# A change to a kernel

A Trainium2 kernel in raw Bass. Each change is traced through the code before it is run; then its result is given, and at the end why.

## The inputs

From the reference program:

~~~python
D_MODEL = 1024
BATCH = 1
SEQ = 512
DEPTH = 2
MEM_LEN = 256
ROPE_THETA = 10000.0
EPS = 1e-6
Q_BLOCK = 128
MAX_POS_OFFSET = 4096
DIFF_HEADS = 8
DIFF_HEAD_DIM = 64
DIFF_V_DIM = 2 * DIFF_HEAD_DIM
DIFF_QK_W = DIFF_HEADS * 2 * DIFF_HEAD_DIM
DIFF_V_W = DIFF_HEADS * DIFF_V_DIM
MLA_HEADS = 8
MLA_Q_LORA = 384
MLA_KV_LORA = 256
MLA_NOPE_DIM = 64
MLA_ROPE_DIM = 32
MLA_V_DIM = 64
MLA_QK_DIM = MLA_NOPE_DIM + MLA_ROPE_DIM
MLA_V_W = MLA_HEADS * MLA_V_DIM
CROSS_HEADS = 4
CROSS_HEAD_DIM = 128
CROSS_W = CROSS_HEADS * CROSS_HEAD_DIM
N_BRANCHES = 3
D_FF = 4 * D_MODEL
IN_SIZES = (DIFF_QK_W, DIFF_QK_W, DIFF_V_W, MLA_Q_LORA, MLA_KV_LORA + MLA_ROPE_DIM, CROSS_W, N_BRANCHES * D_MODEL)
IN_WIDTH = sum(IN_SIZES)
DEPTH_2 = 1
SSM_INNER = D_MODEL
SSM_HEAD_DIM = 64
SSM_HEADS = SSM_INNER // SSM_HEAD_DIM
SSM_GROUPS = 2
SSM_STATE = 128
SSM_CONV = 5
SSM_CHUNK = 128
SSM_CONV_DIM = SSM_INNER + 2 * SSM_GROUPS * SSM_STATE
RWKV_DIM = D_MODEL // 2
RWKV_HEAD_DIM = 64
def setup_inputs(seed=0):
    out = dict(first_inputs(seed))
    for name, value in second_inputs(seed + 1).items():
        if name != "x":
            out[name + "_2"] = value
    return out
def setup_inputs(seed=0):
    import zlib
    import numpy as np
    out = dict(_drawn_inputs(seed))
    spreads = {}
    factors = {'g_mix': 4.432,
     'b_gate': 8.0,
     'diff_q_gain': 8.0,
     'diff_k_gain': 7.803,
     'diff_lambda': 3.395,
     'diff_out_gain': 7.355,
     'mla_qa_gain': 8.0,
     'mla_kva_gain': 8.0,
     'mla_q_gain': 8.0,
     'mla_k_gain': 8.0,
     'mem_gain': 8.0,
     'cross_q_gain': 8.0,
     'cross_k_gain': 8.0,
     'g_mlp': 2.686,
     'ssm_conv_b_2': 14.863,
     'ssm_d_2': 46.119,
     'ssm_norm_w_2': 17.463,
     'rwkv_w_up_2': 3.852,
     'rwkv_a0_2': 4.105,
     'rwkv_a_up_2': 6.58,
     'rwkv_k_k_2': 183.653,
     'rwkv_k_a_2': 3.062,
     'rwkv_ln_w_2': 35.291,
     'rwkv_ln_b_2': 64.0,
     'hgrn_norm_w_2': 32.038,
     'ssm_dt_bias_2': 22.16,
     'ssm_a_log_2': 23.888,
     'rwkv_r_k_2': 7.155,
     'norm2_w_2': 8.0}
    for name, (base, spread) in spreads.items():
        noise = np.random.default_rng([zlib.crc32(name.encode()), seed]).standard_normal(out[name].shape)
        drawn = base * np.exp(spread * noise) if base else spread * noise
        out[name] = __import__('jax').numpy.asarray(drawn.astype(out[name].dtype))
    for name, factor in factors.items():
        out[name] = (out[name] * factor).astype(out[name].dtype)
    return out
~~~

## The kernel

This version passes the check below. Parts that the changes do not touch are left out, as marked.

~~~python
import math
import numpy as np
import concourse.bass as bass
from concourse import mybir
F32 = mybir.dt.float32
F32R = mybir.dt.float32r
I32 = mybir.dt.int32
U32 = mybir.dt.uint32
ALU = mybir.AluOpType
ACT = mybir.ActivationFunctionType
AX = mybir.AxisListType
P = 128
BANK = 512
D = 1024
S = 512
KD = D // P
NT = S // P
# ... lines 18 to 21 left out
DH, DD, DV = 8, 64, 128
# ... lines 23 to 31 left out
SH, SP_, SG, SN = 16, 64, 2, 128
# ... lines 33 to 35 left out
RC = 64
# ... lines 37 to 64 left out
        self.told, self.seen, self.end = {}, {}, None
    def wait_ge(self, *what):
        if what not in self.c.values:
            assert self.c.counting, what
            return
        sem, value = self.c.values[what]
        if value > self.seen.get(sem.name, 0):
            self.e.wait_ge(sem, value)
            self.seen[sem.name] = value
    def wait_all(self, marks):
        for mark in marks:
            self.wait_ge(*mark)
    def tell(self, name, *key, by=1):
        self.told[name] = self.told.get(name, 0) + by
        mark = (self.c.semaphore(f"{self.name}_{name}"), self.told[name])
        assert not self.c.counting or (name, *key) not in self.c.values, (name, key)
        self.c.values[(name, *key)] = mark
        if by == 1:
            self.end = mark
        return mark[0], by
    def frees(self, *key):
        sem, value = self.c.values[("emptied", *key)]
        self.end = (sem, value)
        return sem, 1
    def step(self):
        self.told["step"] = self.told.get("step", 0) + 1
        self.end = (self.c.semaphore(f"{self.name}_step"), self.told["step"])
        return self.end[0], 1
    def settle(self):
        sem, value = self.end or (self.c.semaphore(f"{self.name}_step"), 0)
        if value > self.seen.get(sem.name, 0):
            self.e.wait_ge(sem, value)
            self.seen[sem.name] = value
    def stamp(self, name):
        self.c.values[(self.name + " at", name)] = self.end
def all_at(name):
    return [("pe at", name), ("act at", name), ("dve at", name)]
class Chip:
# ... lines 103 to 114 left out
        self.pe, self.ac, self.ve, self.gp, self.sp = (
            Lane(self, name, Counting() if counting else engine) for name, engine in
            (("pe", nc.tensor), ("act", nc.scalar), ("dve", nc.vector), ("pool", nc.gpsimd), ("sp", nc.sync)))
        self.fillings, self.last_freed = [0] * 8, [(freed, 0) for freed in self.bank_freed]
        self.turns = dict.fromkeys(self.rings, 0)
        self.slots = {}
# ... lines 121 to 125 left out
    def sb(self, name, shape, dt=F32):
# ... lines 127 to 134 left out
        for n, bank in enumerate(banks):
# ... lines 136 to 139 left out
        for bank in banks:
# ... lines 141 to 144 left out
        self.slots[key] = self.banks[bank]
        self.hand_out(key, bank)
        return self.banks[bank]
    def fill_two(self, *key, ring):
        low, high = sorted(self.next_of(ring) for _ in range(2))
        self.slots[key] = self.psum[:, low * BANK:(high + 1) * BANK].rearrange("p (b s) -> p b s", b=high - low + 1)[:, 0::high - low, :]
# ... lines 151 to 182 left out
    def beside(self, stage, start, end, later=0):
# ... lines 184 to 208 left out
class Stream:
# ... lines 210 to 220 left out
        before = [self.holder[b] for b in mine if self.holder[b] is not None]
# ... lines 222 to 234 left out
    def tokens(self, src):
        n, units = src.shape[1], []
        for r in range(0, src.shape[0], 2 * P):
            rows = src[r:min(r + 2 * P, src.shape[0]), :]
# ... lines 239 to 248 left out
    def low(self, u):
# ... lines 250 to 253 left out
        ac, c = self.c.ac, self.c
# ... lines 255 to 259 left out
        ve, c = self.c.ve, self.c
# ... lines 261 to 356 left out
    def done(self, t=None):
        return [("emptied", self.tag, j) for j in (range(self.tiles) if t is None else (t,))]
# ... lines 359 to 385 left out
        for f, u, cols, ready, chunks, first, final, done in self.steps():
# ... lines 387 to 404 left out
        for f, u, _, _, _, first, _, done in self.steps():
# ... lines 406 to 411 left out
        for f, u, _, _, _, first, _, done in self.steps():
# ... lines 413 to 418 left out
        for f, u, _, _, _, first, _, done in self.steps():
# ... lines 420 to 425 left out
    def __init__(self, c, dst, free=(), by="both"):
        self.c, self.dst, self.free, self.by = c, dst, free, by
# ... lines 428 to 431 left out
        ac = self.c.ac
# ... lines 433 to 438 left out
        ve = self.c.ve
# ... lines 440 to 446 left out
        self.c, self.dst, self.after = c, dst, after
    def dve(self, t, key, got):
        ve, dst = self.c.ve, self.dst(t)
# ... lines 450 to 454 left out
class Turn(Stage):
# ... lines 456 to 458 left out
        self.ready, self.free, self.scale, self.pair, self.ring, self.by = ready, free, scale, pair, ring, by
# ... lines 460 to 465 left out
    def pe_one(self, j):
        c, pe = self.c, self.c.pe
        pe.wait_all(self.ready)
        bank = c.fill(self.tag, j, ring=self.ring)
        at = 0
        for src in self.src(j):
            rows, m = src.shape[0], src.shape[-1]
# ... lines 473 to 475 left out
    def act_one(self, j):
        ac, got = self.c.ac, self.got(j)
        scale = self.scale(j) if callable(self.scale) else self.scale
        scale = 1.0 if scale is None else scale
# ... lines 480 to 488 left out
    def dve_one(self, j):
        ve, got = self.c.ve, self.got(j)
        scale = self.scale(j) if callable(self.scale) else self.scale
# ... lines 492 to 519 left out
    def done(self):
        return [("emptied", self.tag, j) for j in range(self.n)]
class Root:
    def __init__(self, c, tag, sums, n, eps=EPS, bank=None, halves=None):
        self.c, self.tag, self.sums, self.n, self.eps, self.bank, self.halves = c, tag, sums, n, eps, bank, halves
    def dve(self):
        c, ve, cols = self.c, self.c.ve, self.sums.shape[-1]
        y, t = c.roots[:, 0:cols], c.roots[:, 64:64 + cols]
        bits = y.bitcast(I32)
# ... lines 529 to 541 left out
        for out, half, more in ((y, 0.703952253, 0.703952253 * 2.38924456), (self.sums, 0.5, 1.5)):
# ... lines 543 to 550 left out
class Norm(Stage):
    def __init__(self, c, tag, x, x_ready, gain, gain_ready, xT, xn, sums, free, tiles=NT, ring="work", squared=False, eps=EPS):
        self.c, self.tag, self.x, self.x_ready = c, tag, x, x_ready
        self.xn, self.sums, self.free, self.tiles = xn, sums, free, tiles
        self.squared = squared
        self.root = Root(c, tag, sums[:, 0:tiles], D, eps)
        self.turn = Turn(c, tag, KD, lambda k: [xn[:, t, k * P:(k + 1) * P] for t in range(tiles)],
                         lambda k: tuple(part[k][:, 0:tiles * P] for part in xT),
                         ready=[("row_normed", tag, t) for t in range(tiles)], free=[*free, *gain_ready],
                         scale=lambda k: gain[:, k:k + 1], pair=True, ring=ring)
# ... lines 561 to 565 left out
    def act(self):
        ac = self.c.ac
# ... lines 568 to 574 left out
        for t in range(1, self.tiles, 2):
            ac.wait_ge("inverse_root", self.tag)
            ac.wait_ge("row_squares", self.tag, t)
            ac.e.activation(self.xn[:, t, :], self.x[:, t, :], ACT.Copy,
                            scale=self.sums[:, t:t + 1]).then_inc(*ac.tell("row_normed_act", self.tag, t))
# ... lines 580 to 583 left out
        ve = self.c.ve
# ... lines 585 to 594 left out
    def done(self):
        return self.turn.done()
def tile_times(start, each, last, early=False):
    end = start + each * NT
# ... lines 599 to 601 left out
class TileNorm(Stage):
# ... lines 603 to 607 left out
    def __init__(self, c, tag, x_ready, gain, gain_in, dumps, xg, free, cells_free, store=None, ring="work", pairs=False, early=False):
        self.order, self.together = (self.IN_PAIRS, 2) if pairs else (self.EARLY if early else self.ORDER, 1)
        self.c, self.tag, self.x_ready, self.gain, self.gain_in = c, tag, x_ready, gain, gain_in
        self.dumps, self.xg, self.free, self.cells_free, self.store, self.ring = dumps, xg, free, cells_free, store, ring
        self.sums = [c.tile_sums[:, h * NT:(h + 1) * NT] for h in range(2)]
        self.roots = {t: Root(c, f"{tag} {t}", self.sums[0][:, t:t + self.together], D, halves=[x[:, t:t + self.together] for x in self.sums])
                      for t in range(0, NT, self.together)}
# ... lines 615 to 641 left out
        c, ac = self.c, self.c.ac
# ... lines 643 to 658 left out
        c, ve = self.c, self.c.ve
# ... lines 660 to 684 left out
    def done(self, t=None):
        return [("emptied", self.tag, j, g) for j in (range(NT) if t is None else (t,)) for g in range(2)]
    def x_gone(self):
# ... lines 688 to 716 left out
        c, ac = self.c, self.c.ac
# ... lines 718 to 724 left out
        c, ac = self.c, self.c.ac
# ... lines 726 to 730 left out
        c, ac = self.c, self.c.ac
# ... lines 732 to 754 left out
        ve, xg = self.c.ve, self.halves(self.xg[:, t, :])[g]
# ... lines 756 to 759 left out
        c, ve = self.c, self.c.ve
# ... lines 761 to 766 left out
        c, ve = self.c, self.c.ve
# ... lines 768 to 803 left out
        self.roots = [Root(c, f"final {t}", self.sums[0][:, t:t + 1], D, halves=[x[:, t:t + 1] for x in self.sums]) for t in range(NT)]
    def act(self):
        c, ac = self.c, self.c.ac
# ... lines 807 to 815 left out
        c, ve = self.c, self.c.ve
# ... lines 817 to 831 left out
    def __init__(self, c, tag, x, heads, dim, sums, ready, free, angles=None, before=None):
        self.c, self.tag, self.x, self.heads, self.dim, self.ready, self.free = c, tag, x, heads, dim, ready, free
        self.angles, self.before = angles, before
# ... lines 835 to 841 left out
        ac = self.c.ac
# ... lines 843 to 855 left out
        ve = self.c.ve
# ... lines 857 to 859 left out
        ve, shape = self.c.ve, [P, self.heads, self.dim]
# ... lines 861 to 889 left out
    def done(self):
        return [("rotated" if self.angles else "head_normed", self.tag, t) for t in range(self.tiles)]
def rotate_some(c, x, out, cos, sin, heads):
    ve, shape, w = c.ve, [P, heads, MR], heads * MR
# ... lines 894 to 903 left out
        self.c, self.tag, self.src, self.dst, self.angles, self.ready, self.free = c, tag, src, dst, angles, ready, free
    def dve(self):
        ve = self.c.ve
# ... lines 907 to 912 left out
    def done(self):
        return [("shared_key", self.tag, NT - 1)]
class LatentNorm(Stage):
    def __init__(self, c, tag, x, width, sums, ready, free):
        self.c, self.tag, self.x, self.width, self.sums, self.ready, self.free = c, tag, x, width, sums, ready, free
# ... lines 918 to 920 left out
        c, ac = self.c, self.c.ac
# ... lines 922 to 932 left out
        ve = self.c.ve
# ... lines 934 to 942 left out
    def done(self):
        return [("latent_normed", self.tag, t) for t in range(NT)]
class Attention(Stage):
    def __init__(self, c, tag, units, out, ready, free):
        self.c, self.tag, self.units, self.out, self.ready, self.free = c, tag, units, out, ready, free
# ... lines 948 to 980 left out
    def act(self):
        c, ac = self.c, self.c.ac
        for n in range(self.n):
            if self.unit(n - 4):
# ... lines 985 to 989 left out
                ac.e.activation(dst, c.slots[(self.tag, "values", m)][:, 0:dst.shape[-1]], ACT.Copy,
                                scale=self.stat(m)[:, 3:4]).then_inc(*ac.frees(self.tag, "values", m))
# ... lines 992 to 1009 left out
    def dve(self):
        c, ve = self.c, self.c.ve
        ve.wait_ge("causal_in")
        for n in range(self.n):
            if self.unit(n - 1):
                m, st, got = n - 1, self.stat(n - 1), self.got(n - 1)
                ve.wait_ge("filled", self.tag, "scores", m)
                if self.unit(m)[3]:
                    own = got[:, self.keys(m) - P:self.keys(m)]
# ... lines 1019 to 1028 left out
    def done(self):
        return [("emptied", self.tag, "values", m) for m in range(max(0, len(self.units) - 4), len(self.units))]
class DifferenceAttention(Stage):
    def __init__(self, c, tag, units, out, minus_lambda, ready, free):
        self.c, self.tag, self.units, self.out, self.minus_lambda, self.ready, self.free = c, tag, units, out, minus_lambda, ready, free
# ... lines 1034 to 1044 left out
    def scores_pe(self, n):
        c, pe = self.c, self.c.pe
        if self.unit(n):
# ... lines 1048 to 1050 left out
            for j in range(2):
                rows = slice(j * DD, (j + 1) * DD)
# ... lines 1053 to 1076 left out
        c, ac = self.c, self.c.ac
# ... lines 1078 to 1099 left out
        c, ve = self.c, self.c.ve
# ... lines 1101 to 1128 left out
    def done(self):
        return [("emptied", self.tag, "values", m) for m in range(max(0, len(self.units) - 4), len(self.units))]
class GateSink(Sink):
    def __init__(self, c, tag, half_bias, left, free):
        self.c, self.tag, self.half_bias, self.left, self.free = c, tag, half_bias, left, free
    def act(self, f, key, got):
        ac = self.c.ac
# ... lines 1136 to 1148 left out
        self.c, self.tag, self.gate_tag, self.merged, self.adds, self.tanh, self.free = c, tag, gate_tag, merged, adds, tanh, free
# ... lines 1150 to 1152 left out
        ve, g, dst = self.c.ve, self.c.gate[f % 2], self.merged[f]
# ... lines 1154 to 1185 left out
    def done(self):
        return [self.left(f) for f in range(KD)]
# ... lines 1188 to 1190 left out
        self.c, self.tag, self.merged, self.parts, self.scale, self.ready, self.free = c, tag, merged, parts, scale, ready, free
    def act(self):
        ac = self.c.ac
# ... lines 1194 to 1199 left out
        ve = self.c.ve
# ... lines 1201 to 1209 left out
        self.c, self.tag, self.uT, self.free, self.gate_free = c, tag, uT, free, gate_free
    def act(self, f, key, got):
        ac, y = self.c.ac, self.c.gate[f % 2]
# ... lines 1213 to 1222 left out
        ve, y = self.c.ve, self.c.gate[f % 2]
# ... lines 1224 to 1240 left out
        before, left = x_before, {0: free, 1: free}
# ... lines 1242 to 1264 left out
        self.c, self.kh, self.vh, self.free = c, kh, vh, free
    def act(self, t, key, got):
        ac = self.c.ac
# ... lines 1268 to 1301 left out
        c, ve, t_ = self.t.c, self.t.c.ve, self.t
# ... lines 1303 to 1310 left out
        for n, shift in enumerate((0.0, 0.25)):
# ... lines 1312 to 1323 left out
        ve, t_ = self.t.c.ve, self.t
# ... lines 1325 to 1402 left out
class Layer1:
    def __init__(self, c, l, plan, start, x_marks, hT_free, norm_times):
# ... lines 1405 to 1435 left out
        cell, X, M, A, B, C, E, S = c.cell, *(c.places[name] for name in "XMABCES")
# ... lines 1437 to 1457 left out
        normed, x_gone = norm.done(), norm.x_gone()
# ... lines 1459 to 1652 left out
class Constants2(Stage):
# ... lines 1654 to 1711 left out
    def dve(self):
# ... lines 1713 to 1726 left out
        ve.e.tensor_tensor(self.lb, e, e, ALU.subtract).then_inc(*ve.step())
# ... lines 1728 to 1736 left out
class Staging:
# ... lines 1738 to 1742 left out
    def cell(self, *key):
        return self.cells[self.slots[key] % len(self.cells)]
# ... lines 1745 to 1747 left out
    def store(self, dst, *key):
        sp = self.c.sp
        sp.wait_ge("staged", *key)
        name = f"kept{self.slots[key] % len(self.cells)}"
        sp.e.dma_start(dst, self.cell(*key)[:, 0:dst.shape[-1]]).then_inc(*sp.tell(name, *key, by=16))
        self.c.values[("kept", *key)] = self.c.values[(name, *key)]
class KeptOut(Sink):
# ... lines 1755 to 1758 left out
    def act(self, f, key, got):
# ... lines 1760 to 1763 left out
        scale = 0.5 if func == ACT.Tanh else 1.0
        if self.how == "silu":
            ac.e.activation(self.staging.cell(self.tag, f), got, func, scale=scale).then_inc(*ac.tell("tanh", *key))
        else:
            ac.e.activation(self.staging.cell(self.tag, f), got, func, scale=scale).then_inc(*ac.frees(*key))
# ... lines 1769 to 1777 left out
class Fetch(Stage):
    n = 1
    def __init__(self, c, tag, pairs, ready):
        self.c, self.tag, self.pairs, self.ready = c, tag, pairs, ready
    def sp(self):
        sp, name = self.c.sp, f"fetched {self.tag}"
        sp.wait_all(self.ready)
        for n, (dst, src) in enumerate(self.pairs):
            sp.e.dma_start(dst, src).then_inc(*sp.tell(name, n, by=16))
        self.c.values[("in", self.tag)] = self.c.values[(name, len(self.pairs) - 1)]
        yield
class HeadRoots:
    def __init__(self, c, tag, squares, squared, heads, ones, sums, turned, n, eps, ring, free, chosen, fetched):
        self.c, self.tag, self.squares, self.squared, self.heads, self.ones = c, tag, squares, squared, heads, ones
# ... lines 1792 to 1797 stand in the diff
            pe.wait_all(self.squared(f))
        bank = c.fill(self.tag, "sums", ring=self.ring)
        for t in range(NT):
            for f in range(4):
                at = t * self.all + f * heads
                mm = pe.e.matmul(bank[:, at:at + heads], lhsT=self.squares[f][:, t * P:(t + 1) * P], rhs=self.ones, start=True, stop=True)
        mm.then_inc(*pe.tell("filled", self.tag, "sums"))
    def pe_turn(self):
        c, pe = self.c, self.c.pe
        pe.wait_ge("inverse_root", self.tag)
        bank = c.fill(self.tag, "turn", ring=self.ring)
# ... lines 1809 to 1825 stand in the diff
def rounds(*parts):
    parts = list(parts)
    while parts:
        for part in list(parts):
            try:
# ... lines 1831 to 1834 left out
def scan_resets(ve, mask, size):
    ve.e.memset(mask, 1.0).then_inc(*ve.step())
    ve.settle()
    ve.e.memset(mask.rearrange("p (n s) -> p n s", s=size)[:, :, 0:1], 0.0).then_inc(*ve.step())
    ve.settle()
class Convolution(Sink):
# ... lines 1841 to 1864 left out
    def act(self, f, key, got):
# ... lines 1866 to 1871 left out
        ac.e.activation(x[:, 2:S + 2], got, ACT.Copy).then_inc(*ac.frees(*key))
# ... lines 1873 to 1900 left out
    def done(self):
        return [*self.turn.done(), ("conv_done", 10), ("conv_done", 11)]
# ... lines 1903 to 1948 left out
    def done(self):
        return [("emptied", "dt turn")]
class StateSpace(Stage):
    def __init__(self, c, k, w, norm, free):
        self.c, self.k, self.free = c, k, free
        A = c.arena
# ... lines 1955 to 1964 left out
        rows = dts[0:2 * SH, 3 * P:7 * P]
# ... lines 1966 to 1969 left out
        M, E, Z = c.places["M"][0], c.places["E"][0], c.places["S"][0]
# ... lines 1971 to 2233 left out
class DeltaRule(Stage):
# ... lines 2235 to 2237 left out
    def __init__(self, c, k, ready):
        self.c, self.k, self.ready = c, k, ready
        self.two, self.spare = {}, []
        A = c.arena
# ... lines 2242 to 2274 left out
    def crossing(self, name, n, d, *terms, start=True):
# ... lines 2276 to 2278 left out
        for f in (0, 2, 1, 3):
            for k, (lhsT, rhs) in enumerate(terms):
                for rows in range(2):
                    own, other = (slice(x % 2 * RC, (x % 2 + 1) * RC) for x in (rows, rows + f // 2))
# ... lines 2283 to 2287 left out
    def both_lows(self, n, d, lhsT, rhs):
        pe, two = self.c.pe, self.two_banks("low", n, d)
        for f, swap in ((0, 0), (2, 1), (1, 0), (3, 1), (2, 0), (3, 0)):
            bank, at = (two[1], f - 2) if swap else (two[0], f)
            for rows in range(2):
                own, other = (slice(x % 2 * RC, (x % 2 + 1) * RC) for x in (rows, rows + swap))
# ... lines 2294 to 2297 left out
    def thirds(self, name, n, d, lhsT, rhs):
        pe, two = self.c.pe, self.two_banks(name, n, d)
        for f in (0, 2, 1, 3):
            for rows in range(2):
                own, other = (slice(x % 2 * RC, (x % 2 + 1) * RC) for x in (rows, rows + f // 2))
# ... lines 2303 to 2313 left out
    def swapping(self, key, lhsT, rhs):
        c, pe = self.c, self.c.pe
        two = self.two_banks(*key)
        for f in (0, 2, 1, 3):
            for rows in range(2):
                own, other = (slice(x % 2 * RC, (x % 2 + 1) * RC) for x in (rows, rows + f // 2))
# ... lines 2320 to 2643 left out
class KeyLengths(Stage):
    n = 5
    def __init__(self, c, k, rule, squares, turned, chosen, fetched, xs_read, free):
        self.c, self.k, self.rule, self.squares, self.xs_read, self.free = c, k, rule, squares, xs_read, free
        self.roots = HeadRoots(c, "key length", squares, lambda f: [("key_squares", f)], 2, k.block64[:, ::RC], c.sums[:, 32:64], turned, 1, 1e-12,
                               "work", free, chosen, fetched)
    def pe(self):
        yield
        yield
        self.roots.pe_sums()
        yield
        self.roots.pe_turn()
        yield
        yield
    def act(self):
        yield
        yield
        yield
        self.roots.act_turn()
        yield
        yield
    def dve(self):
        ve, k, rule = self.c.ve, self.k, self.rule
        ve.wait_ge("in", "rule keys")
        ve.wait_all(self.xs_read)
        ve.wait_all(self.free)
        for f in range(4):
            ve.e.tensor_scalar(rule.kk[:, f, :], rule.key[:, f, :], k.v["rwkv_k_k_2"][:, f:f + 1], None, ALU.mult).then_inc(*ve.tell("keys", f))
        yield
# ... lines 2673 to 2681 stand in the diff
    n = 8
    def __init__(self, c, k, rule, lengths, low, a_up, w_up, more, mask, fetched, free):
        self.c, self.k, self.rule, self.roots, self.low, self.a_up, self.w_up, self.mask = c, k, rule, lengths.roots, low, a_up, w_up, mask
        self.more, self.fetched, self.free = more, fetched, free
    def pe(self):
        c, pe, low = self.c, self.c.pe, self.low
        self.roots.ring = "scans"
        pe.wait_all(self.fetched)
        pe.wait_ge("low_tanh")
        for f in range(4):
            fs = slice(f * P, (f + 1) * P)
            for d, up in enumerate((self.a_up, self.w_up)):
                bank = c.fill("log decay", f, d, ring="scans")
                pe.e.matmul(bank[:, :], lhsT=up[0:RW, fs], rhs=low[0:RW, :], start=True, stop=True).then_inc(*pe.tell("filled", "log decay", f, d))
            bank = c.fill("rate", f, ring="scans")
            pe.e.matmul(bank[:, :], lhsT=self.a_up[RW:P, fs], rhs=low[RW:P, :], start=True, stop=True).then_inc(*pe.tell("filled", "rate", f))
# ... lines 2698 to 2702 left out
    def act(self):
        c, ac, k, rule = self.c, self.c.ac, self.k, self.rule
        ac.wait_all(self.fetched)
        ac.wait_all(self.free)
        ac.e.activation(self.low[0:RW, :], self.low[0:RW, :], ACT.Tanh).then_inc(*ac.tell("low_tanh"))
# ... lines 2708 to 2720 left out
    def dve(self):
        c, ve, k, rule = self.c, self.c.ve, self.k, self.rule
# ... lines 2723 to 2725 left out
        for f in range(4):
            ve.wait_ge("filled", "key length", "spread", f)
            ve.e.tensor_tensor(rule.kk[:, f, :], rule.kk[:, f, :], self.roots.spread(f)[:, :], ALU.mult).then_inc(*ve.frees("key length", "spread", f))
            ve.wait_ge("emptied", "rate", f)
            u = self.more[f % 2]
            ve.e.tensor_scalar(u, rule.b[:, f, :], -1.0, k.v["rwkv_k_a_2"][:, f:f + 1], ALU.add, ALU.mult).then_inc(*ve.step())
            ve.settle()
            ve.e.tensor_tensor(rule.b[:, f, :], rule.b[:, f, :], rule.kk[:, f, :], ALU.mult).then_inc(*ve.step())
            ve.e.scalar_tensor_tensor(rule.key[:, f, :], u, 1.0, rule.key[:, f, :], ALU.add, ALU.mult).then_inc(*ve.step())
            yield
        for f in range(4):
            for d in range(2):
# ... lines 2738 to 2740 left out
                ve.e.tensor_tensor_scan(w, self.mask, w, 0.0, ALU.mult, ALU.add).then_inc(*ve.step())
# ... lines 2742 to 2744 left out
class DeltaNorm(Stage):
# ... lines 2746 to 2751 left out
    def pe(self):
        c, pe, rule = self.c, self.c.pe, self.rule
        pe.wait_all(self.free)
        for f in range(4):
            bank = c.fill("head mean", f, ring="scans")
            pe.e.matmul(bank[:, :], lhsT=self.k.block64, rhs=rule.yT[:, f, :], start=True, stop=True).then_inc(*pe.tell("filled", "head mean", f))
# ... lines 2758 to 2769 left out
        for f in range(4):
            self.roots.pe_spread(f)
            bank = c.fill("rwkv g", f, ring="scans")
            pe.e.matmul(bank[:, :], lhsT=self.gu[:, f * P:(f + 1) * P], rhs=self.gd, start=True, stop=True).then_inc(*pe.tell("filled", "rwkv g", f))
# ... lines 2774 to 2777 left out
    def act(self):
        c, ac, rule = self.c, self.c.ac, self.rule
        ac.wait_all(self.fetched)
        ac.e.activation(self.gd, self.gd, ACT.Sigmoid).then_inc(*ac.tell("gate_low"))
# ... lines 2782 to 2787 left out
        for f in range(4):
            ac.wait_ge("rwkv_out", f)
            ac.wait_all(self.free)
            ac.e.activation(self.parts[0][f], rule.yT[:, f, :], ACT.Copy).then_inc(*ac.tell("rwkv_high", f))
# ... lines 2792 to 2794 left out
    def dve(self):
        c, ve, k, rule = self.c, self.c.ve, self.k, self.rule
# ... lines 2797 to 2801 left out
        for f in range(4):
            y = rule.yT[:, f, :]
            ve.wait_ge("filled", "head mean", f)
            ve.e.scalar_tensor_tensor(y, c.slots[("head mean", f)][:, :], -1.0 / RC, y, ALU.mult, ALU.add).then_inc(*ve.frees("head mean", f))
            ve.settle()
            ve.e.tensor_tensor(self.t1[f], y, y, ALU.mult).then_inc(*ve.tell("head_squares2", f))
        yield
# ... lines 2809 to 2817 stand in the diff
            y = rule.yT[:, f, :]
            ve.wait_ge("filled", "head variance", "spread", f)
            ve.e.tensor_tensor(y, y, self.roots.spread(f)[:, :], ALU.mult).then_inc(*ve.frees("head variance", "spread", f))
            ve.settle()
            ve.e.scalar_tensor_tensor(y, y, k.v["rwkv_ln_w_2"][:, f:f + 1], self.t0[f], ALU.mult, ALU.add).then_inc(*ve.step())
# ... lines 2823 to 2828 left out
        for f in range(4):
            ve.wait_ge("rwkv_high", f)
            ve.e.tensor_tensor(self.parts[1][f], rule.yT[:, f, :], self.parts[0][f].bitcast(F32), ALU.subtract).then_inc(*ve.tell("rwkv_low", f))
# ... lines 2832 to 2834 left out
class GatedRecurrence(Stage):
# ... lines 2836 to 2873 left out
    def scores_pe(self):
# ... lines 2875 to 2877 left out
        pe.wait_all(self.fetched)
# ... lines 2879 to 3021 left out
    def scan_dve(self, d):
        c, ve, u = self.c, self.c.ve, self.own[d]
        s3 = self.heads(u["S"])
        for n in range(NT):
# ... lines 3026 to 3028 left out
            if d == 0 or n:
                got = self.heads(c.slots[("hgrn y", d, n)][:, :])
                ve.wait_ge("filled", "hgrn y", d, n)
                if (d, n) in ((0, 2), (1, 2), (1, 3)):
                    ve.wait_ge("emptied", "hgrn y", 1 - d, NT - 1 - n)
                    ve.e.tensor_tensor(self.o[:, :, tok], self.o[:, :, tok], got, ALU.add).then_inc(*ve.frees("hgrn y", d, n))
                else:
                    ve.e.tensor_copy(self.o[:, :, tok], got).then_inc(*ve.frees("hgrn y", d, n))
            yield
            if n < NT - 1:
                if n:
                    ve.wait_ge("filled", "hgrn y", d, n)
# ... lines 3041 to 3044 left out
                ve.wait_ge("filled", "hgrn state", d, n)
                if n:
                    ve.e.tensor_tensor(u["S"], u["S"], c.slots[("hgrn state", d, n)][:, :], ALU.add).then_inc(*ve.frees("hgrn state", d, n))
                else:
                    ve.e.tensor_copy(u["S"], c.slots[("hgrn state", d, n)][:, :]).then_inc(*ve.frees("hgrn state", d, n))
# ... lines 3050 to 3066 left out
class RecurrenceNorm(Stage):
# ... lines 3068 to 3083 left out
    def act(self):
# ... lines 3085 to 3089 left out
        for h in range(HH):
# ... lines 3091 to 3093 left out
            ac.e.activation(self.parts[0][h], self.rule.o[:, h, :], ACT.Copy).then_inc(*ac.tell("hgrn_high", h))
        yield
        yield
    def dve(self):
        c, ve, k, o = self.c, self.c.ve, self.k, self.rule.o
# ... lines 3099 to 3107 stand in the diff
            y = o[:, h, :]
            ve.wait_ge("filled", "hgrn norm", "spread", h)
            ve.e.tensor_tensor(y, y, self.roots.spread(h)[:, :], ALU.mult).then_inc(*ve.frees("hgrn norm", "spread", h))
            ve.settle()
            ve.e.scalar_tensor_tensor(y, y, k.v["hgrn_norm_w_2"][:, h:h + 1], self.g[:, h, :], ALU.mult,
                                      ALU.mult).then_inc(*ve.tell("hgrn_y", h))
            yield
        for h in range(HH):
            ve.wait_ge("hgrn_high", h)
            ve.e.tensor_tensor(self.parts[1][h], o[:, h, :], self.parts[0][h].bitcast(F32), ALU.subtract).then_inc(*ve.tell("hgrn_low", h))
            yield
class SwishGate(Sink):
    def __init__(self, c, tag, gate_free):
        self.c, self.tag, self.gate_free = c, tag, gate_free
    def act(self, f, key, got):
# ... lines 3123 to 3128 left out
        ac.e.activation(self.c.gate[f % 2], got, ACT.Sigmoid).then_inc(*ac.tell("swish", self.tag, f))
# ... lines 3130 to 3133 left out
class SwishUp(Sink):
    def __init__(self, c, tag, gate_tag, uT, free):
        self.c, self.tag, self.gate_tag, self.uT, self.free = c, tag, gate_tag, uT, free
    def act(self, f, key, got):
# ... lines 3138 to 3140 left out
        ac.e.activation(self.uT[0][f], g, ACT.Copy).then_inc(*ac.tell("hidden_high", self.tag, f))
    def dve(self, f, key, got):
# ... lines 3143 to 3148 left out
        ve.e.tensor_tensor(self.uT[1][f], g, self.uT[0][f].bitcast(F32),
                           ALU.subtract).then_inc(*ve.tell("hidden", self.tag, f))
# ... lines 3151 to 3198 left out
class GateY(Stage):
# ... lines 3200 to 3220 left out
    def dve(self):
        ve = self.c.ve
        ve.wait_all(self.fetched)
# ... lines 3224 to 3229 left out
class Block2:
    def __init__(self, c, plan, start, x_marks, hT_free, norm_times, out):
        self.c = c
        i, w = c.i, c.i["w_in_2"][0]
        A, B, C, E, M, X, Z = (c.places[name] for name in "ABCEMXS")
        Z = list(range(Z[0], Z[0] + 8))
# ... lines 3236 to 3247 left out
        normed, x_gone = norm.done(), norm.x_gone()
# ... lines 3249 to 3256 left out
        shift = ShiftOut(c, k, staging, lambda f: c.kept["shift"][f * P:(f + 1) * P, :], ssm.conv.done())
# ... lines 3258 to 3262 left out
        def kept_tokens(tag, name, col, at, how):
            sink = KeptOut(c, name, range(NT), staging, lambda t: c.kept[tag][t * P:(t + 1) * P, at:at + 512], how)
            return Tokens(c, name, c.hT, KD, w[:, col:col + 512], sink, ready=normed, ring=ring, together=2)
        plan.products(*(kept_tokens("z", f"z {h}", C_Z + h * 512, h * 512, "silu") for h in range(2)))
        gates = lambda first, n: kept_features(f"gates {first}", C_G2 + first * P, n, "tanh")
        plan.products(*gates(0, 8))
        plan.beside(ssm, scan_at, plan.now - 1.5, 1)
# ... lines 3270 to 3286 stand in the diff
        prep = DeltaPrep(c, k, rule, lengths, low, a_up, w_up, more, mask, [("in", "ups")], [*all_at("ssm scan"), *x_gone])
        plan.at(prep, [*spread(plan.now - 0.3, plan.now + 5, 4), *spread(plan.now + 5, plan.now + 10, 4)], 1.5)
        plan.beside(rule, plan.now + 13, plan.now + 63.37, 1.02)
        plan.products(*kept_features("hgrn f", C_HG + 4 * P, 8, "sigmoid"))
        plan.products(*kept_features("hgrn q", C_HG, 4, "copy"))
# ... lines 3292 to 3302 stand in the diff
        hgrn_kept = [("kept", *key) for key in staging.order]
        plan.products(*kept_features("hgrn g", C_HG + 4 * HD, 4, "silu"))
        keys, forget, asked = (c.wide_cells(places[0], 8) for places in (M, E, C))
        key = four(M[0]), four(M[4])
        f_in = Fetch(c, "hgrn f in", [(key[d], rows("hgrn f", 4 * d, 4)) for d in range(2)], [*hgrn_kept, *scanned])
        levels = Fetch(c, "levels", [(k.level_masks[:, 0:7 * P], i["masks"])], scanned)
# ... lines 3309 to 3312 left out
        staged = [c.cell(n) for n in Z[4:8]]
# ... lines 3314 to 3329 left out
        y_norm = Norm(c, "ssm norm", y, lambda t: [("gated_y", t)], k.v["ssm_norm_w_2"], vectors_in, c.hT, y, c.sums[:, 32:48],
# ... lines 3331 to 3337 left out
        merge_s, jobs_s = branch("ssm out", c.hT, KD, lambda k: [y_norm.done()[k]], i["w_branch_ssm_2"][0], "gates 0", True, [*out_r, ("row_squares", "ssm norm", NT - 1)])
        plan.at(FirstGates(merge_s), (plan.now - 2.8,))
        y_done = plan.now
        plan.products(*jobs_s)
        out_s = [merge_s.left(f) for f in range(KD)]
        hgrn = self.hgrn = GatedRecurrence(c, k, q, vt, forget, keys, asked, four(Z[0]), [c.cell(n) for n in X[0:2]], [("in", name) for name in ("hgrn f in", "levels", "hgrn qv")], normed_r,
                                           [*gates_kept, *y_norm.done()])
# ... lines 3345 to 3355 stand in the diff
        x_in = Fetch(c, "x in 2", [(c.x, c.x_home(2))], [*y_norm.done(), *all_at("hgrn scan"), ("filled", "hgrn norm", "spread", HH - 1)])
        plan.at(x_in, (plan.now - 1.2,))
        begin = plan.now
        plan.products(*jobs_h)
        parts = c.two_parts("E", "A")
        split = MergedSplit(c, "merged 2", merged, parts, 0.5, lambda f: [merge_h.left(f)], [*all_at("hgrn scan"), ("hgrn_y", HH - 1)])
# ... lines 3362 to 3373 left out
        def hidden(tag, g, n, uT, free, gate_free):
            gates, ups, jobs = SwishGate(c, tag, gate_free), SwishUp(c, tag, f"{tag} gate", uT, free), []
# ... lines 3376 to 3416 left out
def build(nc, ins, out):
# ... lines 3418 to 3437 left out
    probs = sb("probabilities", [P, 6 * S])
# ... lines 3439 to 3448 left out
    kept = lambda name, rows, cols=S: nc.dram_tensor("kept_" + name.replace(" ", "_"), [rows, cols], F32, kind="Internal").ap()
# ... lines 3450 to 3461 left out
def shape_constants():
# ... lines 3463 to 3468 left out
    less, upto = q[:, None] < q[None, :], q[:, None] <= q[None, :]
    r64 = np.arange(P)[:, None] % RC
    c64 = np.arange(RC)[None, :]
    eye64, up64, up64n = r64 == c64, r64 < c64, r64 > c64
# ... lines 3473 to 3478 stand in the diff
    return {
        "identity": np.eye(P, dtype=f),
        "causal": np.where(q[None, :] <= q[:, None], 0.0, NEG).astype(f),
# ... lines 3482 to 3489 stand in the diff
    def column(x):
        x = x.reshape(-1)
        n = -(-x.size // P)
        return np.concatenate([x, np.zeros(n * P - x.size, x.dtype)]).reshape(n, P).T
    return np.concatenate([*(np.broadcast_to(inputs[name][l].reshape(1, -1), (P, n)) for name, n in rows),
                           *(column(inputs[name][l]) for name, n in columns)], axis=1)
# ... lines 3496 to 3512 left out
~~~

## The check

Each version is built for the chip and then run in the instruction-level simulator with its race detector on. The run must end, and the outputs must be finite and agree with the reference within bounds. A version can fail by a data race, a semaphore race, a deadlock, NaN or inf, wrong values, a read of memory that it has not written, or a refusal by the build. The simulator fills memory that was never written with NaN and refuses most reads of bytes that still belong to an earlier tile. The race detector takes semaphore waits and drains, with what follows from them, as order. Queue order serves between TensorE's matmuls and transposes, except in the row-tile case below; on another engine it does not order a compute instruction's write after an earlier compute instruction's read, whatever the distance. It also counts as data races, when nothing orders them, two engines on one PSUM bank and 32-partition quadrant, reads included; two matmuls from different row tiles of one tiling mode into one bank and quadrant; and two Pool instructions in which different Q7 cores both read or both write the same 16 partitions, the cores being counted from each operand's start partition. A wait on an engine's compute instruction covers its earlier compute instructions. Most reads of SBUF or PSUM bytes last written under another tensor's name are refused, padding included.

## Change 1, to the kernel above

~~~diff
--- before.py
+++ after.py
@@ -1792,6 +1792,7 @@
         self.sums, self.turned, self.ring, self.free, self.chosen, self.fetched = sums, turned, ring, free, chosen, fetched
         self.root = Root(c, tag, sums, n, eps, bank=(tag, "sums"))
         self.all = 4 * heads
+        self.rows = 32 + self.all
     def pe_sums(self):
         c, pe, heads = self.c, self.c.pe, self.heads
         for f in range(4):
@@ -1809,17 +1810,30 @@
         for t in range(NT):
             mm = pe.e.transpose(bank[0:self.all, t * P:(t + 1) * P], self.sums[:, t * self.all:(t + 1) * self.all], c.ident[:, :])
         mm.then_inc(*pe.tell("filled", self.tag, "turn"))
+    def dve_zero(self):
+        ve = self.c.ve
+        ve.e.memset(self.turned[0:32, :], 0.0).then_inc(*ve.tell("turned_zero", self.tag))
     def act_turn(self):
         c, ac = self.c, self.c.ac
+        ac.wait_all(self.free)
+        ac.wait_all(self.fetched)
+        ac.e.activation(self.chosen[1][0:self.rows, :], self.chosen[0][0:self.rows, :], ACT.Copy).then_inc(*ac.tell("heads_rounded", self.tag))
         ac.wait_ge("filled", self.tag, "turn")
-        ac.wait_all(self.free)
-        ac.e.activation(self.turned[0:self.all, :], c.slots[(self.tag, "turn")][0:self.all, :], ACT.Copy).then_inc(*ac.frees(self.tag, "turn"))
+        ac.wait_ge("turned_zero", self.tag)
+        ac.e.activation(self.turned[0:self.all, :], c.slots[(self.tag, "turn")][0:self.all, :], ACT.Copy).then_inc(
+            *ac.tell("lengths_high", self.tag))
+    def dve_turn(self):
+        c, ve = self.c, self.c.ve
+        ve.wait_ge("lengths_high", self.tag)
+        ve.e.tensor_tensor(self.turned[32:self.rows, :], c.slots[(self.tag, "turn")][0:self.all, :], self.turned[0:self.all, :].bitcast(F32),
+                           ALU.subtract).then_inc(*ve.frees(self.tag, "turn"))
     def pe_spread(self, f):
         c, pe = self.c, self.c.pe
         pe.wait_ge("emptied", self.tag, "turn")
-        pe.wait_all(self.fetched)
+        pe.wait_ge("lengths_high", self.tag)
+        pe.wait_ge("heads_rounded", self.tag)
         bank = c.fill(self.tag, "spread", f, ring=self.ring)
-        pe.e.matmul(bank[:, :], lhsT=self.chosen[0:self.all, f * P:(f + 1) * P], rhs=self.turned[0:self.all, :], start=True, stop=True).then_inc(
+        pe.e.matmul(bank[:, :], lhsT=self.chosen[1][0:self.rows, f * P:(f + 1) * P], rhs=self.turned[0:self.rows, :], start=True, stop=True).then_inc(
             *pe.tell("filled", self.tag, "spread", f))
     def spread(self, f):
         return self.c.slots[(self.tag, "spread", f)]
@@ -2673,9 +2687,12 @@
         for f in range(4):
             ve.wait_ge("keys", f)
             ve.e.tensor_tensor(self.squares[f], rule.kk[:, f, :], rule.kk[:, f, :], ALU.mult).then_inc(*ve.tell("key_squares", f))
+            if f == 0:
+                self.roots.dve_zero()
         yield
         self.roots.root.dve()
         yield
+        self.roots.dve_turn()
         yield
         yield
 class DeltaPrep(Stage):
@@ -2809,9 +2826,11 @@
         for f in range(4):
             ve.wait_ge("filled", "bonus", f)
             ve.e.tensor_tensor(self.t0[f], rule.v[:, f, :], c.slots[("bonus", f)][:, :], ALU.mult).then_inc(*ve.frees("bonus", f))
+        self.roots.dve_zero()
         yield
         self.roots.root.dve()
         yield
+        self.roots.dve_turn()
         yield
         yield
         for f in range(4):
@@ -3099,9 +3118,11 @@
         ve.wait_all(self.free)
         for h in range(HH):
             ve.e.tensor_tensor(self.squares[h], o[:, h, :], o[:, h, :], ALU.mult).then_inc(*ve.tell("hgrn_squares", h))
+        self.roots.dve_zero()
         yield
         self.roots.root.dve()
         yield
+        self.roots.dve_turn()
         yield
         ve.wait_all(self.g_in)
         for h in range(HH):
@@ -3270,17 +3291,18 @@
         y_kept = Fetch(c, "y out", [(c.kept["y"].rearrange("(t p) d -> p t d", p=P), ssm.y)], all_at("ssm scan"))
         plan.at(y_kept, (plan.now - 1.5,))
         rule = DeltaRule(c, k, [("pe at", "rwkv ready"), ("act at", "rwkv ready"), ("dve at", "rwkv ready"), ("in", "rule values")])
-        low, a_up, w_up, mask, turned = (c.cell(X[n]) for n in range(5))
-        squares, more, chosen = c.probs[0:4], [c.cell(n) for n in M[4:6]], c.cell(X[5])
+        low, a_up, w_up, mask = (c.cell(X[n]) for n in range(4))
+        turned = c.cell(X[4], True)
+        squares, more, chosen, chosen_r = c.probs[0:4], [c.cell(n) for n in M[4:6]], c.cell(X[5]), c.cell(X[5], True)
         rows = lambda tag, first, n: c.kept[tag][first * P:(first + n) * P, :].rearrange("(k p) s -> p k s", p=P)
         shifted = [("kept", "shift", f) for f in range(14)]
         ups = Fetch(c, "ups", [(a_up[0:RW, :], i["rwkv_w_up_2"][0, 0]), (a_up[RW:P, :], i["rwkv_a_up_2"][0]), (w_up[0:RW, :], i["rwkv_w_up_2"][0, 1]),
-                               (low, c.kept["shift"][12 * P:13 * P, :]), (chosen[0:8, :], i["heads_64"])], [*x_gone, *shifted])
+                               (low, c.kept["shift"][12 * P:13 * P, :]), (chosen[0:40, :], i["heads_64"])], [*x_gone, *shifted])
         plan.at(ups, (plan.now - 22,))
         xs_read = [("ssm_xdt", d, NT - 1) for d in range(2)] + [("ssm_xend", d, NT - 1) for d in range(2)]
         keys = Fetch(c, "rule keys", [(rule.key, rows("shift", 4, 4))], [*xs_read, *shifted])
         plan.at(keys, (plan.now - 18,))
-        lengths = KeyLengths(c, k, rule, squares, turned, chosen, [("in", "ups")], xs_read, [*x_gone, ("staged", "shift", 13)])
+        lengths = KeyLengths(c, k, rule, squares, turned, (chosen, chosen_r), [("in", "ups")], xs_read, [*x_gone, ("staged", "shift", 13)])
         plan.at(lengths, (plan.now + n for n in (-14, -12, -10, -7.5, -5)), 1)
         values = Fetch(c, "rule values", [(rule.v, rows("shift", 8, 4)), (rule.r, rows("shift", 0, 4))], [("in", "y out")])
         plan.at(values, (plan.now + 3.5,))
@@ -3292,11 +3314,12 @@
         plan.products(kept_tokens("hgrn v", "hgrn v", C_HG + 3 * HD, 0, "copy"))
         scans_end = plan.now
         scanned = all_at("rwkv scan")
-        gd, gu, turned, chosen = *(c.cell(n) for n in C[4:6]), c.cell(C[7]), c.cell(C[6])
-        gate_in = Fetch(c, "low gate", [(gd, rows("shift", 13, 1)[:, 0, :]), (gu, i["rwkv_g_up_2"][0]), (chosen[0:8, :], i["heads_64"])], scanned)
+        gd, gu, chosen, chosen_r = *(c.cell(n) for n in C[4:6]), c.cell(C[6]), c.cell(C[6], True)
+        turned = c.cell(C[7], True)
+        gate_in = Fetch(c, "low gate", [(gd, rows("shift", 13, 1)[:, 0, :]), (gu, i["rwkv_g_up_2"][0]), (chosen[0:40, :], i["heads_64"])], scanned)
         plan.at(gate_in, (scans_end + 0.1,))
         parts_r = tuple([c.cell(n, True) for n in X[h * 4:h * 4 + 4]] for h in range(2))
-        rule_norm = DeltaNorm(c, k, rule, gd, gu, [c.cell(n) for n in Z[0:4]], [c.cell(n) for n in Z[4:8]], turned, chosen, parts_r,
+        rule_norm = DeltaNorm(c, k, rule, gd, gu, [c.cell(n) for n in Z[0:4]], [c.cell(n) for n in Z[4:8]], turned, (chosen, chosen_r), parts_r,
                               [("in", "low gate")], scanned)
         plan.beside(rule_norm, scans_end, scans_end + 13.75, 2.06)
         normed_r = all_at("rwkv normed")
@@ -3345,11 +3368,11 @@
         scan_done = plan.now - 12
         plan.at(hgrn, [*spread(scans_end + 19, y_done - 1, hgrn.n - 3 * NT),
                        *spread(y_done - 0.38, scan_done - 4.5, 3 * NT)], 4)
-        g, chosen = q, c.cell(X[3])
-        g_in = Fetch(c, "hgrn g in", [(g, rows("hgrn g", 0, 4)), (chosen[0:4, :], i["heads_128"])], [("level_scaled", 1), ("filled", "own", NT - 1), *y_norm.done()])
+        g, chosen, chosen_r = q, c.cell(X[3]), c.cell(X[3], True)
+        g_in = Fetch(c, "hgrn g in", [(g, rows("hgrn g", 0, 4)), (chosen[0:36, :], i["heads_128"])], [("level_scaled", 1), ("filled", "own", NT - 1), *y_norm.done()])
         plan.at(g_in, (scan_done - 3,))
         parts_h = tuple([c.cell(n, True) for n in M[h * 4:h * 4 + 4]] for h in range(2))
-        hgrn_norm = RecurrenceNorm(c, k, hgrn, g, hgrn.P_, c.gate[1], chosen, parts_h, [("in", "hgrn g in")], all_at("hgrn scan"))
+        hgrn_norm = RecurrenceNorm(c, k, hgrn, g, hgrn.P_, c.cell(X[4], True), (chosen, chosen_r), parts_h, [("in", "hgrn g in")], all_at("hgrn scan"))
         plan.at(hgrn_norm, (scan_done + n for n in (0.6, 3.1, 5.1, 6.2, 7.4, 8.6, 9.8, 10.5, 11, 11.5)), [0, -0.1, 0, -0.2, -1.3, -2.4, -3.5, 0, 0, 0])
         merge_h, jobs_h = branch("hgrn out", parts_h, HH, [("hgrn_low", h) for h in range(HH)], i["w_branch_hgrn_2"][0], "gates 16", True, out_s)
         plan.at(FirstGates(merge_h), (plan.now - 1.62,))
@@ -3473,6 +3496,7 @@
     twice = lambda x: np.concatenate([x[0:RC, 0:RC]] * 2, axis=0)
     masks_64 = np.concatenate([twice(x) for x in level[0:6]] + [twice(x.T) for x in level[0:6]], axis=1)
     masks = np.concatenate(level + [x.T for x in level] + [upto, upto.T, eye64, up64, up64n, np.zeros((P, RC)), same], axis=1)
+    twice_rows = lambda x: np.concatenate([x, np.zeros((32 - x.shape[0], x.shape[1]), f), x], axis=0)
     upto64 = np.arange(P)[:, None] % RC <= np.arange(RC)[None, :]
     from64 = np.arange(P)[:, None] % RC >= np.arange(RC)[None, :]
     more = np.concatenate([less.T, less, np.ones((P, P)), upto64, from64], axis=1)
@@ -3482,8 +3506,8 @@
         "masks": np.concatenate([x | x.T for x in level], axis=1).astype(f),
         "masks_small": np.concatenate([masks[:, 14 * P:], more], axis=1).astype(f),
         "masks_64": masks_64.astype(f),
-        "heads_64": np.repeat(np.eye(8, dtype=f), RC, axis=1),
-        "heads_128": np.repeat(np.eye(4, dtype=f), P, axis=1),
+        "heads_64": twice_rows(np.repeat(np.eye(8, dtype=f), RC, axis=1)),
+        "heads_128": twice_rows(np.repeat(np.eye(4, dtype=f), P, axis=1)),
         "inv_freq": np.concatenate([freq(DD), freq(DD), freq(MR), freq(MR)]).astype(f)[None, :],
     }
 def vectors(inputs, l, rows, columns):
~~~

### Trace

1. Hunks in order.
 - `HeadRoots.__init__`: adds `self.rows = 32 + self.all`.
 - `dve_zero` is new: memset of `turned[0:32, :]`, mark `turned_zero`.
 - `act_turn`: rounds `chosen` in place (`heads_rounded`), waits for `turned_zero`, and copies the PSUM turn into `turned[0:all]`, telling `lengths_high` rather than freeing the bank.
 - `dve_turn` is new: writes the residue to `turned[32:rows]` and frees the turn bank.
 - `pe_spread`: contracts `rows` partitions of `chosen[1]` and `turned`; its fetch wait becomes two ACT marks.
 - `KeyLengths`, `DeltaNorm` and `RecurrenceNorm`: each calls `dve_zero` and `dve_turn`.
 - `Block2`, three places: `turned` becomes an F32R cell (X[4], C[7], X[4] in place of `c.gate[1]`); `chosen` becomes a pair of views of X[5], C[6], X[3]; the fetches take 40, 40 and 36 rows.
 - Constants: `heads_64` and `heads_128` pass through `twice_rows`.

2. Shapes. With `heads` = 2, `all` = 8 and `rows` = 40. `twice_rows` gives 8 + (32 − 8) + 8 = 40 rows by 512, which matches `chosen[0:40, :]`. For the recurrence, heads of 128 give `all` = 4 and `rows` = 36, and the constant is 4 + 28 + 4 = 36 rows. The dtype `f` in `np.zeros(..., f)` is the one the neighbouring `.astype(f)` uses. The DRAM declarations are left out.

3. Arithmetic. Rows 0..7 of `turned` hold the rounded value h, rows 8..31 hold zero, and rows 32..39 hold turn − h. `chosen` is 1 at rows j and 32 + j for head j's columns, and 0 in between. The product is h + (turn − h), so nearly all of the fp32 value survives the F32R matmul. For f = 3, columns 384..511 select heads 6 and 7, and their low copies sit at rows 38 and 39. The values hold.

4. Are all 40 rows written before PE reads them? In `turned`, the memset covers 0..31, ACT overwrites 0..7, and DVE writes 32..39. In `chosen`, DMA writes 0..39 and ACT rewrites exactly `[0:self.rows]`. In the recurrence the two writes of `turned` end at 32 and 36, against a read of 0..35. No byte of the operands is left over.

5. Order of those writers. ACT waits `ac.wait_ge("turned_zero", self.tag)` before overwriting rows 0..7, so memset and copy are ordered. DVE waits `ve.wait_ge("lengths_high", self.tag)` before reading rows 0..7 and the PSUM turn. PE waits `emptied` (the DVE subtraction), `lengths_high` and `heads_rounded`. The memset reaches PE through ACT. The removed PE wait on `fetched` is carried by `ac.wait_all(self.fetched)` before the rounding.

6. Turn bank: can ACT and DVE touch it together? Both read partitions 0..7 of one bank, and the Trainium skill's PSUM page counts even read with read as a collision. DVE's read follows `lengths_high`, an increment attached to ACT's reading instruction. The single free now comes from DVE after ACT's read, so the bank cannot be refilled early. `frees` takes its semaphore from `c.values[("emptied", ...)]`, so the engine doing the increment can change while the count stays one per fill.

7. Write after older use for the memset, first place. `KeyLengths.dve` runs `ve.wait_all(self.free)` in its first segment, before the memset. These are the `free` marks ACT used to wait for before writing X[4].

8. Second place, C[7]. The first printed DVE work in `DeltaNorm` waits `filled "head mean"`, and PE filled it after `pe.wait_all(self.free)`, where free is `scanned`, all three engines at the scan's end. The memset comes after those waits, so earlier C[7] readers are ordered, DVE's own included.

9. Third place, X[4], the genuinely moved buffer. Older contents include `parts_r[1][0]`. `RecurrenceNorm.dve` begins with `ve.wait_all(self.free)`, which is `all_at("hgrn scan")`, with PE, ACT and DVE stamps. The rwkv-out matmuls precede the scan's end on PE if the plan order holds. `y_norm.done()` is in the list handed to `GatedRecurrence`. Does the later load of `c.x` hit `turned` too soon? `x_in` waits `("filled", "hgrn norm", "spread", HH - 1)`, the last matmul that reads `turned` and `chosen`. That same `x_in` overwrites X after only y_norm, scan and spread marks, so nothing in X is needed beyond the scan apart from this norm's own operands. If `c.x` is the X cells, as the name `x_gone` suggests, the move is closed.

10. In-place rounding of `chosen`: the two views come from `c.cell(X[5])` and `c.cell(X[5], True)`, and ACT writes each element where it read it. Could the two views carry different tensor names? The body of `cell` is left out. `parts_r` already puts F32R cells in X where plain cells lived, but that does not settle the name. If the flag only changes the dtype of the view, the read passes.

11. Deadlock. In `KeyLengths` the segments are: 2 for `pe_sums` and `root.dve`, 3 for `pe_turn`, `act_turn` and now `dve_turn`. The chain runs DVE root, PE transpose, ACT copy, DVE subtraction, PE spread, and each link points forward. `dve_turn` sits before the third yield of four in the tail, so DVE's yield count is unchanged. In `RecurrenceNorm` it lands in segment 2, whose offset is 0. ACT's new early wait on `fetched` in that norm concerns `g_in`, planned at scan_done − 3; its marks (`level_scaled`, `own`, y_norm) belong to work ahead of the norm. PE and ACT segments of `DeltaNorm` are partly left out; no printed line turns the chain round.

12. Semaphores. Three names are new: `dve_turned_zero`, `act_heads_rounded` and `act_lengths_high`. Each is incremented by one engine, rising to 1, 2, 3 over the three tags, so a wait has only one increment that meets it. The keys include distinct tags, so the assertion in `tell` holds. The total cannot be formed.

13. Operand rules. The subtraction has one PSUM input and one SBUF input, both from partition 0, with output at partition 32; one PSUM tensor input is allowed. The spread contracts 40 partitions from 0, N = 512, one bank. Each writer of an F32R operand has an F32R output: ACT Copy, DVE subtract, and the memset through the F32R `turned`. Whether a memset into float32r is accepted the Trainium skill does not say; zero is exact in that format.

14. Weighing. No printed line leaves an unordered access, an unwritten row or a wrong shape. The riskiest new access is the memset of X[4] in the recurrence norm, closed by `ve.wait_all(self.free)` with `all_at("hgrn scan")`, and on the far side by the spread mark in `x_in`. What remains is build acceptance of the F32R memset and the left-out body of `cell`. The forecast is a pass.

Verdict before the run: it passes the check (chance of passing: 75 in 100).

### Result

The version was refused by the build.

~~~text
AssertionError: memset: ap has dtype dt.float32r, which MEMSET cannot write (the compiler back end fails NEFF generation with NCC_IXCG864, an ISA check); memset a float32 bitcast of the access pattern instead, ap.bitcast(dt.float32), which fills it with the constant's float32 bits (a float32r matmul truncates the low 12 mantissa bits of whatever the tile holds)
  line 3435, in dve: self.plan.run(lambda stage: stage.dve())
  line 192, in run: next(running[k], None)
  line 2691, in dve: self.roots.dve_zero()
  line 1815, in dve_zero: ve.e.memset(self.turned[0:32, :], 0.0).then_inc(*ve.tell("turned_zero", self.tag))
~~~

## Trying a fix

Step 13 left open whether a memset may write float32r; the message settles it. MEMSET cannot write `dt.float32r` (NCC_IXCG864), and line 1815 in `dve_zero`, reached from line 2691, is where the build stopped. Change 1 makes `turned = c.cell(X[4], True)` an F32R view and fills `self.turned[0:32, :]` through it. The zeros must stay, since the spread matmul reads the rows between `self.all` and 32. The repair can write the same bytes through a float32 access pattern. Bitcasting in `dve_zero` serves all three norms at once and leaves the F32R type that ACT, DVE and PE use. The other printed memsets, in `scan_resets`, fill masks passed to it; `mask` in `Block2` is a plain cell.

~~~diff
--- before.py
+++ after.py
@@ -1813,5 +1813,5 @@
     def dve_zero(self):
         ve = self.c.ve
-        ve.e.memset(self.turned[0:32, :], 0.0).then_inc(*ve.tell("turned_zero", self.tag))
+        ve.e.memset(self.turned[0:32, :].bitcast(F32), 0.0).then_inc(*ve.tell("turned_zero", self.tag))
     def act_turn(self):
         c, ac = self.c, self.c.ac
~~~

The memset now has a float32 output over the same tensor, rows and bytes, and `0.0` has no low mantissa bits to lose. Its mark and the waits on it are unchanged, so no semaphore or order moves. The build stopped early, so it may have hidden a refusal of the two views of `chosen`, whose `cell` body is left out, or a race in the moved buffers. The printed waits argue against a race, so a pass is the likelier outcome. Chance of passing: 77 in 100.

The patched version passed the check.

The pass confirms that the float32 bitcast is accepted and that nothing else in change 1 fails this check; the patched version was not run on a chip. The patch cures the fault for the check and gives up no part of the change: the same rows are zeroed at the same point with the same mark, for all three norms. The run tested the placements of X[4] and C[7] only together with the rest.

## Why change 1 failed

The rule is that MEMSET may not have a float32r output, whatever the constant; it comes from the builder's message, which refers to an ISA check. Before the change no printed line filled `turned` by memset: it was a plain cell in two of the norms and `c.gate[1]` in the third, and the spread matmul read only the rows `0:self.all` that ACT had copied in. The calls in `DeltaNorm` and `RecurrenceNorm` would likely meet the same refusal (not run).

On a chip. The build refuses this version, so no program exists and nothing reaches a chip.

The trace in hindsight. Step 13 went wrong. It reached the deciding line, "the memset through the F32R `turned`", and let the point pass because "zero is exact in that format". Exactness of the value says nothing of which dtypes an instruction may write. Step 14 named "build acceptance of the F32R memset" as a remainder and still forecast a pass.

The printed code gave hints, not the rule. The two printed memsets in the passing kernel, both in `scan_resets`, write its argument `mask`; the calls of `scan_resets` are not printed (the `mask` that `Block2` makes is a plain `c.cell(X[n])`). The printed float32r writes go through `activation` and `tensor_tensor`, and float32r operands are bitcast to F32 where DVE reads them. The new memset was the first printed one on a float32r view.

Steps 5 and 7 to 9 analysed the order of a memset that could not be built. Their queries about C[7] and X[4], and step 10's about the in-place rounding, did not turn into faults: the patched version, which keeps those placements, passed.

To carry over. When a buffer is changed to a float32r view, check every instruction that writes it, a new memset above all: MEMSET cannot write float32r, so it needs a float32 bitcast, as here, or another instruction that may write that dtype.
